# A change to a kernel

A Trainium2 kernel in Tile. Each change is traced through the code before it is run; then its result is given, and at the end why.

## The inputs

From the reference program:

~~~python
D_MODEL = 1024
BATCH = 1
SEQ = 512
DEPTH = 1
GRID_W = 64
CTX_LEN = 256
HEAD_DIM = 64
A_HEADS = 4
A_KV_HEADS = 2
A_WIDTH = A_HEADS * HEAD_DIM
A_KV_WIDTH = A_KV_HEADS * HEAD_DIM
HY_WIDTH = 256
HY_ORDER = 2
HY_IN = (HY_ORDER + 1) * HY_WIDTH
HY_BANDS = 16
HY_EMB_DIM = 1 + 2 * HY_BANDS
HY_HIDDEN = 64
HY_FILTER_CH = 2 * HY_ORDER * HY_WIDTH
HY_FAST_DECAY = 0.3
HY_SLOW_DECAY = 1.5
HY_TARGET = 1e-2
D_HEADS = 4
D_VALUE_DIM = 2 * HEAD_DIM
D_WIDTH = D_HEADS * D_VALUE_DIM
D_QK_WIDTH = D_HEADS * 2 * HEAD_DIM
MIX_WIDTH = A_WIDTH + HY_WIDTH + D_WIDTH
IN_SPLITS = (A_WIDTH, A_WIDTH + A_KV_WIDTH, A_WIDTH + 2 * A_KV_WIDTH, A_WIDTH + 2 * A_KV_WIDTH + HY_IN, A_WIDTH + 2 * A_KV_WIDTH + HY_IN + D_QK_WIDTH, A_WIDTH + 2 * A_KV_WIDTH + HY_IN + 2 * D_QK_WIDTH)
IN_WIDTH = A_WIDTH + 2 * A_KV_WIDTH + HY_IN + 2 * D_QK_WIDTH + D_WIDTH
D_FF = 2816
ROPE_THETA = 10000.0
Q_BLOCK = 128
EPS = 1e-6
kernel_name = 'hybrid_parallel_heads_flow_block'
~~~

The reference program's inputs, by name, type and shape:

~~~text
x: float32 [1, 512, 1024]
c: float32 [1, 1024]
ctx: float32 [1, 256, 1024]
c_ctx: float32 [1024]
norm1_g: float32 [1, 1024]
norm2_g: float32 [1, 1024]
w_mod: float32 [1, 1024, 6144]
b_mod: float32 [1, 6144]
w_in: float32 [1, 1024, 2816]
qn_a: float32 [1, 64]
kn_a: float32 [1, 64]
qn_d: float32 [1, 64]
kn_d: float32 [1, 64]
lam_q1: float32 [1, 64]
lam_k1: float32 [1, 64]
lam_q2: float32 [1, 64]
lam_k2: float32 [1, 64]
hy_conv_w: float32 [1, 3, 768]
hy_conv_b: float32 [1, 768]
hy_fw1: float32 [1, 33, 64]
hy_fb1: float32 [1, 64]
hy_fw2: float32 [1, 64, 64]
hy_fb2: float32 [1, 64]
hy_fw3: float32 [1, 64, 1024]
hy_fb3: float32 [1, 1024]
hy_freq: float32 [1, 64]
hy_bias: float32 [1, 2, 256]
g_out: float32 [1, 1024]
w_out: float32 [1, 1024, 1024]
w_up: float32 [1, 1024, 5632]
ffn_conv_w: float32 [1, 3, 2816]
ffn_conv_b: float32 [1, 2816]
w_down: float32 [1, 2816, 1024]
~~~

## The kernel

This version passes the check below. Parts that the changes do not touch are left out, as marked.

~~~python
import math
import numpy as np
import concourse.bass as bass
import concourse.tile as tile
from concourse import mybir
F32 = mybir.dt.float32
F32R = mybir.dt.float32r
AF = mybir.ActivationFunctionType
ALU = mybir.AluOpType
AX = mybir.AxisListType
PSUM = bass.MemoryType.PSUM
NOSYNC = mybir.DependencyInfo(mybir.DependencyClass.NoSync, mybir.DependencyReason.DATA)
P = 128
POOL_COMBINE = lambda tt: True
WO_LO = "ppppvvvv"
D_C, D_T, D_V = 1, 3, 5
LATE = 16
WO_AT = (24, 26, 28)
TAIL = (2, 0, 0, 0, 0, 0, 7, 0, 0, 2)
EVAC_A = lambda c, hh: True
D = 1024
T = 512
TC = 256
NK = D // P
FF = 2816
NFF = FF // P
EPS = 1e-6
LAM_INIT = 0.8 - 0.6 * math.exp(-0.3 * 0)
QK_SCALE = 64 ** -0.5
C_C, C_CC, C_N1, C_N2, C_HW, C_HB, C_GO, C_BM, C_FB1, C_FB2, C_FREQ, C_LAM, C_BS, NCOL = (
    0, 8, 16, 24, 32, 50, 56, 64, 96, 97, 98, 99, 103, 119)
def block_kernel(tc, x, ctxt, small, ffs, wmod1, wmod2, whyd, wqkvd, woutd, wupd, wdownd,
                 fw1d, fw2d, fw3d, hbiasd, gains, identd, zTd, decayd, dftd, coefd, roped, out, dbg=None):
    nc = tc.nc
    V, S, G, T_ = nc.vector, nc.scalar, nc.gpsimd, nc.tensor
    dma = nc.sync.dma_start
    def pool(name, bufs=1, side="left", space=None):
        kw = dict(name=name, bufs=bufs, reuse_waits="tile")
        if space is not None:
            kw["space"] = space
        else:
            kw["side"] = side
        cm = tc.tile_pool(**kw)
        p = cm.__enter__()
        p_close[id(p)] = cm
        return p
    p_close = {}
    def close(p):
        p_close.pop(id(p)).__exit__(None, None, None)
    def f(ap):
        return ap.bitcast(F32)
    def hi_of(dst, src, eng):
        if eng == "a":
            return S.copy(dst, src)
        elif eng == "v":
            V.tensor_copy(dst, src)
        else:
            G.tensor_scalar(dst, src, 1.0, 0.0, ALU.mult, ALU.add)
    def lo_of(dst, src, hi, eng):
        e = V if eng == "v" else G
        return e.tensor_tensor(dst, src, f(hi), ALU.subtract)
    def mm3(o, ah, al, bh, bl, start, stop):
        i0 = T_.matmul(o, ah, bh, start=start, stop=False)
        T_.matmul(o, ah, bl, start=False, stop=False)
        return i0, T_.matmul(o, al, bh, start=False, stop=stop)
    class Bank:
        def __init__(self, tile_):
            self.t, self.last = tile_, None
        def mm3(self, o, ah, al, bh, bl, stop):
            i0, i1 = mm3(o, ah, al, bh, bl, self.last is None, stop)
            if self.last is not None:
                tc.add_manual_dep(i0.ins, self.last.ins.name, NOSYNC, reason="order in the bank")
            self.last = i1
    cst = pool("cst")
    wp = pool("wp")
# ... lines 76 to 80 left out
    def pa(name):
        return psB.tile([P, 512], F32, tag="a", bufs=3, name=name)
    def pt(name):
        return psB.tile([P, 512], F32, tag="t", bufs=3, name=name)
    def pp(name):
        return psB.tile([P, 512], F32, tag="p", bufs=2, name=name)
    def big(name, shape=(P, 1024)):
        t = tmp.tile([P, 1024], F32, tag="b", bufs=4, name=name)
        return t
    class Stream:
        def __init__(self, pl, units, heng, leng, rb=3, hb=2, tag="w", rpl=None):
            self.pl, self.units, self.heng, self.leng = pl, units, heng, leng
            self.rb, self.hb, self.tag = rb, hb, tag
            self.rpl, self.rtag = (rpl, "wr") if rpl is not None else (pl, tag + "r")
            self.raw, self.split = {}, {}
        def load(self, i):
            if i < len(self.units) and i not in self.raw:
                r = self.rpl.tile([P, 1024], F32, tag=self.rtag, bufs=self.rb, name=f"{self.tag}r{i}")
                dma(r, self.units[i])
                self.raw[i] = r
        def prep(self, i):
            if i < len(self.units) and i not in self.split:
                self.load(i)
                r = self.raw[i]
                h = self.pl.tile([P, 1024], F32R, tag=self.tag + "h", bufs=self.hb, name=f"{self.tag}h{i}")
                l = self.pl.tile([P, 1024], F32R, tag=self.tag + "l", bufs=self.hb, name=f"{self.tag}l{i}")
                hi_of(h, r, self.heng(i))
                lo_of(l, r, h, self.leng(i))
                self.split[i] = (h, l)
        def get(self, i, ahead=None):
            a = self.hb if ahead is None else ahead
            for j in range(i, i + a):
                self.prep(j)
            for j in range(i + a, i + a + self.rb - 1):
                self.load(j)
            return self.split[i]
    fil = pool("fil", side="right")
    fil1 = pool("fil1", side="right")
    smA = fil1.tile([NCOL, P], F32, name="smA")
    dma(smA, small)
    ident = cst.tile([P, P], F32, name="ident")
    dma(ident, identd)
    zT = fil1.tile([33, T], F32, name="zT")
    dma(zT, zTd)
    fw1 = fil1.tile([33, 64], F32, name="fw1")
    dma(fw1, fw1d)
    rowt = [fil.tile([2, 512], F32, tag="rows", bufs=1, name=f"rows{n}") for n in range(3)]
    mraw = {}
    def mod1_load(*units):
        for i in units:
            mraw[i] = raw1.tile([P, 1024], F32, tag="r", bufs=7, name=f"mraw{i}")
            ins = dma(mraw[i], wmod1[i])
        return ins
    def mod1_spare(i, pl, nm, shape):
        r = pl.tile(shape, F32, tag=nm, bufs=1, name=f"mraw{i}")
        r2 = r.rearrange("p a c -> p (a c)")
        for j in range(r2.shape[1] // 1024):
            mraw[i + j] = r2[:, j * 1024:(j + 1) * 1024]
            dma(mraw[i + j], wmod1[i + j])
    mod1_load(4)
    fw2 = fil1.tile([P, 64], F32, name="fw2")
# ... lines 142 to 144 left out
    fw3 = fil1.tile([65, 1024], F32, name="fw3")
    dma(fw3, fw3d)
    mod1_load(6)
    decay = fil1.tile([P, 4, 256], F32, name="decay")
    dma(decay, decayd.rearrange("(a p) c -> p a c", p=P))
    hbias = fil.tile([1, 512], F32, name="hbias")
# ... lines 151 to 153 left out
    ones = cst.tile([P, P], F32, name="ones")
    V.memset(ones, 1.0)
    epsc = cst.tile([P, 1], F32, name="epsc")
    V.memset(epsc, EPS)
    mhalf = cst.tile([P, 64], F32, name="mhalf")
    V.memset(mhalf, -0.5)
    def rstd_of(o, ss, n, k):
        G.tensor_scalar(o, ss, 1.0 / n, EPS, ALU.mult, ALU.add)
        G.tensor_tensor(o, o, mhalf[:, :k], ALU.pow)
    cols = cst.tile([P, NCOL], F32, name="cols")
    t0 = pt("smAT")
    T_.transpose(t0[:, :NCOL], smA, ident[:NCOL, :NCOL])
    V.tensor_copy(cols, t0[:, :NCOL])
    sv = cst.tile([P, 16], F32, name="sv")
    S.activation(sv, cols[:, C_C:C_C + 16], AF.Silu)
    scol = cst.tile([P, 8, 2], F32, name="scol")
    for v in range(2):
        V.tensor_copy(scol[:, :, v], sv[:, 8 * v:8 * v + 8])
    TWO_PI = 2.0 * math.pi
# ... lines 173 to 175 left out
    MAGIC = 1.5 * 2.0 ** 23
    PI_LO = 3.1415925
    def ftmp(name):
        return fil.tile([P, 512], F32, tag="tmp", bufs=9, name=name)
    def sin_layer(dst, ps, bcol, name):
        ar, kk = ftmp(name + "a")[:, :256], ftmp(name + "k")[:, :256]
        V.tensor_scalar(ar, ps, cols[:, bcol:bcol + 1], cols[:, C_FREQ:C_FREQ + 1], ALU.add, ALU.mult)
        V.tensor_scalar(kk, ar, 1.0 / TWO_PI, MAGIC, ALU.mult, ALU.add)
        V.tensor_scalar(kk, kk, -MAGIC, None, ALU.add)
        for cw in (CW1, CW2, CW3):
            V.scalar_tensor_tensor(ar, kk, -cw, ar, ALU.mult, ALU.add)
        ins = V.tensor_scalar(ar, ar, PI_LO, -PI_LO, ALU.min, ALU.max)
        for o, i in dst:
            S.activation(o, ar[i], AF.Sin)
        return ins
    mps = pp("modc")
    def mod1_columns(n):
        for i in range(4):
            c = 8 + 8 * n + 2 * i
            T_.matmul(mps[:, c:c + 2], rowt[n][:, i * P:(i + 1) * P], ident[0:2, 0:2], start=True, stop=True)
    def mod1_steps():
        for n in range(3):
            t0 = pt(f"mod{n}")
            for k in range(8):
                w = mraw[4 + 4 * n + k // 2]
                T_.matmul(t0[0:2], scol[:, k], w[:, (k % 2) * 512:(k % 2 + 1) * 512], start=k == 0, stop=k == 7)
                if k == 1 and n:
                    mod1_columns(n - 1)
                if k == 7:
                    S.copy(rowt[n], t0[0:2])
                yield
    macc = [raw1.tile([P, 512], F32, name=f"mac{v}") for v in range(2)]
    def shift_step(u):
        for k in (2 * u, 2 * u + 1):
            r = mraw[u][:, (k % 2) * 512:(k % 2 + 1) * 512]
            for v in range(2):
                w = sv[:, 8 * v + k:8 * v + k + 1]
                if k == 0:
                    V.tensor_scalar(macc[v], r, w, None, ALU.mult)
                else:
                    ins = V.scalar_tensor_tensor(macc[v], r, w, macc[v], ALU.mult, ALU.add)
        return ins
    def shift_sums():
        for i in range(4):
            for v in range(2):
                T_.matmul(mps[:, 2 * i + v:2 * i + v + 1], macc[v][:, i * P:(i + 1) * P], ones[:, 0:1],
                          start=True, stop=True)
    mod1_run = mod1_steps()
    def mod1(n):
        for _ in range(n):
            next(mod1_run, None)
    dft = {}
    names = ("ce", "se", "co", "so", "ceT", "seT")
    def load_dft(g):
        pl, tg, bf = (raw1, "r", 7) if g < 2 else (wp, "wr", 3)
        stage = pl.tile([P, 1024], F32, tag=tg, bufs=bf, name=f"dft_{g}")
        st = stage.rearrange("p (m a f) -> p m a f", m=2, a=2)
        dma(st, dftd[2 * g:2 * g + 2].rearrange("m (a p) f -> p m a f", p=P))
        h = dfp.tile([P, 2, 2, 256], F32R, name=f"dfh{g}")
        l = dfp.tile([P, 2, 2, 256], F32R, name=f"dfl{g}")
        hi_of(h, st, "a")
        lo_of(l, st, h, "p")
        for j in range(2):
            dft[names[2 * g + j]] = (h[:, j], l[:, j])
    ss = cst.tile([P, 6], F32, name="ss1")
    sx = cst.tile([P, 2, 6], F32, name="sx1")
    rs = cst.tile([P, 6], F32, name="rs1")
    xn = {}
    def normalise(a):
        xo = big(f"xo{a}")
        dma(xo, x[a * P:(a + 1) * P, :] if a < 4 else ctxt[(a - 4) * P:(a - 3) * P, :])
        for j in range(2):
            junk = ftmp(f"xs{a}{j}") if a < 4 else hm_of(f"xs{a}{j}")
            S.activation(junk, xo[:, j * 512:(j + 1) * 512], AF.Square, accum_out=sx[:, j, a:a + 1])
        G.tensor_tensor(ss[:, a:a + 1], sx[:, 0, a:a + 1], sx[:, 1, a:a + 1], ALU.add)
        rstd_of(rs[:, a:a + 1], ss[:, a:a + 1], D, 1)
        G.tensor_scalar(xo, xo, rs[:, a:a + 1], 0.0, ALU.mult, ALU.add)
        xn[a] = xo
    A14 = dfp.tile([P, 5, 512], F32, name="A14")
    A2 = dfp.tile([P, 4, 512], F32, name="A2")
    coef = dfp.tile([P, 4, 6], F32, name="coef")
    rn = dfp.tile([P, 512], F32, name="rn")
    last = [None] * 6
    fold = {"s": {}, "d": {}}
    def fold_of(kind, i):
        src = sd[:, :, "sd".index(kind)]
        for nm, op, e in (("p", ALU.add, V), ("m", ALU.subtract, G if i else V)):
            o = ftmp(f"fp{kind}{nm}{i}")
            e.tensor_tensor(o, src[:, i], src[:, i + 2], op)
            h = fop.tile([P, 512], F32R, tag=f"fh{nm}{i}", bufs=1, name=f"fh{kind}{nm}{i}")
            l = fop.tile([P, 512], F32R, tag=f"fl{nm}{i}", bufs=1, name=f"fl{kind}{nm}{i}")
            last[0] = hi_of(h, o, "a")
            last[1] = lo_of(l, o, h, "v" if kind == "s" or nm == "p" else "p")
            fold[kind][nm, i] = (h, l)
    def transform(o, mat, m, src, parts=(1, 0)):
        mh, ml = dft[mat]
        for i in parts:
            h, l = src(i)
            mm3(o, mh[:, i, m * P:(m + 1) * P], ml[:, i, m * P:(m + 1) * P], h, l, i == 1, i == 0)
    spec = {}
    def spectrum(kind, mt, parts=(1, 0)):
# ... lines 277 to 292 left out
    def transposed(grp, dh, dl, v, hm_tile):
        n = len(grp) * P
        for k in range(NK):
            t0 = pt(f"xT{v}{k}")
            for j, a in enumerate(grp):
                T_.transpose(t0[:, j * P:(j + 1) * P], xn[a][:, k * P:(k + 1) * P], ident)
            hm = hm_tile(f"hm{v}{k}")
            if k % 2:
                last[2] = V.tensor_scalar(hm[:, :n], t0[:, :n], gs1[:, v, k:k + 1], modc[:, k, v:v + 1], ALU.mult, ALU.add)
            else:
                S.activation(hm[:, :n], t0[:, :n], AF.Identity, scale=gs1[:, v, k:k + 1], bias=modc[:, k, v:v + 1])
            last[3] = hi_of(dh[:, k], hm[:, :n], "a")
            last[4 + k % 2] = lo_of(dl[:, k], hm[:, :n], dh[:, k], "p" if k % 2 else "v")
            yield
    order = tc.manual_schedule(engines={mybir.EngineType.PE})
    order.__enter__()
    lower, upper = slice(0, 64), slice(64, P)
    t0 = pa("f1")
    for h_, sl in ((0, lower), (1, upper)):
        T_.matmul(t0[sl, :256], fw1, zT[:, h_ * 256:(h_ + 1) * 256], start=True, stop=True)
    h1 = fil1.tile([P, 256], F32, name="h1")
    sin_layer([(h1, slice(0, P))], t0[:, :256], C_FB1, "s1")
    mod1(2)
    h2 = fil1.tile([65, T], F32, name="h2")
    V.memset(h2[64:65], 1.0)
    t0 = pa("f2")
    for sl in (lower, upper):
        T_.matmul(t0[sl, :256], fw2[sl], h1[sl], start=True, stop=True)
    ins = sin_layer([(h2[0:64, :256], lower), (h2[0:64, 256:], upper)], t0[:, :256], C_FB2, "s2")
    mod1(4)
# ... lines 323 to 330 left out
    sd = fil.tile([P, 4, 2, 512], F32, name="sd")
    hf0 = fil.tile([P, 512], F32, name="hf0")
    l1 = pp("l1")
    hsum = {}
    def filter_part(a):
        hf, habs = [], []
        for d in range(2):
            t0 = pa(f"f3_{a}{d}")
            T_.matmul(t0, h2[:, a * P:(a + 1) * P], fw3[:, d * 512:(d + 1) * 512], start=True, stop=True)
            hf.append(hf0 if a == 0 and d == 0 else ftmp(f"hf{a}{d}"))
            V.tensor_tensor(hf[d].rearrange("p (o c) -> p o c", o=2), t0.rearrange("p (o c) -> p o c", o=2),
                            decay[:, a:a + 1, :].broadcast_to([P, 2, 256]), ALU.mult)
# ... lines 343 to 349 left out
    def filter_norm(n):
        T_.matmul(l1, ones, hsum[aorder[n]], start=n == 0, stop=n == 3)
    for n, a in enumerate(aorder):
        filter_part(a)
        if n < 3:
# ... lines 355 to 371 left out
    nrm = fil.tile([P, 512], F32, name="nrm")
    S.activation(nrm, l1, AF.Identity, bias=epsc)
    with tc.issue_after(last[0].ins):
        for a in (0, 1):
            normalise(a)
        mod1_load(12, 13)
        for a in (2, 3):
            normalise(a)
    loaded = mod1_load(14, 15)
    spectrum("s", 0, (1,))
# ... lines 382 to 398 left out
    modc = cst.tile([P, 16, 2], F32, name="modc")
    mv = mps[:, :32].rearrange("p (i v) -> p i v", v=2)
    V.tensor_tensor(modc, mv, cols[:, C_BS:C_BS + 16].unsqueeze(2).broadcast_to([P, 16, 2]), ALU.add)
    gs1 = cst.tile([P, 2, 8], F32, name="gs1")
# ... lines 403 to 406 left out
    hTh = hTp.tile([P, NK, T], F32R, name="hTh")
    hTl = hTp.tile([P, NK, T], F32R, name="hTl")
    hm_of = lambda name: tmp.tile([P, 512], F32, tag="hm", bufs=2, name=name)
    tr = transposed((0, 1, 2, 3), hTh, hTl, 0, ftmp)
    for n in range(NK):
        next(tr)
        if n in (1, 3, 5):
            spectrum("d", (n + 1) // 2)
    order.__exit__(None, None, None)
    hT_end = last[3], last[5]
    with tc.issue_after(last[2].ins):
# ... lines 418 to 421 left out
    cTh = cTp.tile([P, NK, TC], F32R, name="cTh")
    cTl = cTp.tile([P, NK, TC], F32R, name="cTl")
    hyp = pool("hyp", side="right")
    yhn = qk.tile([P, 4, 256], F32, tag="yhn", bufs=1, name="yhn")
    pmh = hyp.tile([P, 4, 256], F32R, tag="pmh", bufs=1, name="pmh1")
    pml = hyp.tile([P, 4, 256], F32R, tag="pml", bufs=1, name="pml1")
    xg = [hyp.tile([P, 4, 256], F32, name=f"xg{i}") for i in range(2)]
# ... lines 429 to 431 left out
    for u in range(6):
        wh, wl = shy.get(u)
        if u == 2:
            load_dft(2)
        wh, wl = (w.rearrange("p (k c) -> p k c", k=NK) for w in (wh, wl))
        part, ct = u // 2, u % 2
        o = pa(f"hy{u}")
        for k in range(NK):
            mm3(o, wh[:, k], wl[:, k], hTh[:, k], hTl[:, k], k == 0, k == NK - 1)
        ut = hyp.tile([P, T], F32, tag="ut", bufs=2, name=f"ut{u}")
# ... lines 442 to 445 left out
        fo = hyp.tile([P, T], F32, tag="fo", bufs=1, name=f"ufo{u}")
# ... lines 447 to 453 left out
        t0 = pt(f"hyT{u}")
# ... lines 455 to 469 left out
    def conv(order, pmh, pml):
        oc = slice(order * 256, (order + 1) * 256)
        PM = {"P": Bank(pp(f"P{order}")), "M": Bank(pp(f"M{order}"))}
        for mt in range(4):
# ... lines 474 to 480 left out
            t1 = hyp.tile([P, 2, 256], F32, tag="t1", bufs=2, name=f"t1{order}{mt}")
            t2 = hyp.tile([P, 2, 256], F32, tag="t2", bufs=2, name=f"t2{order}{mt}")
# ... lines 483 to 486 left out
            yh_ = hyp.tile([P, 2, 256], F32R, tag="yh", bufs=2, name=f"yh{order}{mt}")
            yl_ = hyp.tile([P, 2, 256], F32R, tag="yl", bufs=2, name=f"yl{order}{mt}")
# ... lines 489 to 496 left out
        ms = hyp.tile([P, 512], F32, tag="t1", bufs=2, name=f"ms{order}")
# ... lines 498 to 500 left out
        for a, op, e in ((0, ALU.add, V), (2, ALU.subtract, G)):
            t = hyp.tile([P, 512], F32, tag="t2", bufs=2, name=f"pm{order}{a}")
            V.tensor_tensor(t, PM["P"].t, ms, op)
# ... lines 504 to 506 left out
    pmh2 = hyp.tile([P, 4, 256], F32R, tag="pmh", bufs=1, name="pmh2")
    pml2 = hyp.tile([P, 4, 256], F32R, tag="pml", bufs=1, name="pml2")
    fl = lambda t, a: t[:, a:a + 2].rearrange("p a c -> p (a c)")
    for a, op in ((0, ALU.add), (2, ALU.subtract)):
        t = hyp.tile([P, 512], F32, tag="t2", bufs=2, name=f"zf{a}")
# ... lines 512 to 515 left out
    ssh = cst.tile([P, 4], F32, name="ssh")
    for a in range(4):
        t = hyp.tile([P, 512], F32, tag="t1", bufs=2, name=f"yhsq{a}")
        S.activation(t[:, :256], yhn[:, a], AF.Square, accum_out=ssh[:, a:a + 1])
    rsh = cst.tile([P, 4], F32, name="rsh")
# ... lines 521 to 528 left out
    qd = qk.tile([P, 4, 512], F32, tag="qd", bufs=1, name="qd")
    qa = qk.tile([P, 4, 256], F32, tag="qa", bufs=1, name="qa")
    kd = [vy.tile([P, 6, 256], F32, tag=f"kd{i}", bufs=1, name=f"kd{i}") for i in range(2)]
    ka = vy.tile([P, 6, P], F32, name="ka")
    gbc = tmp.tile([P, 4, 64], F32, name="gbc")
    for i in range(4):
        dma(gbc[:, i, :], gains[i:i + 1, :].broadcast_to([P, 64]))
    rope = tmp.tile([P, 2, 4, 64], F32, name="rope")
    dma(rope, roped.rearrange("s (a p) d -> p s a d", p=P))
    def tables(i):
        a = tmp.tile([P, 4, 64], F32, tag="cg", bufs=2, name=f"cg{i}")
        b = tmp.tile([P, 4, 64], F32, tag="sg", bufs=2, name=f"sg{i}")
        gb = gbc[:, i:i + 1, :].broadcast_to([P, 4, 64])
        with tc.issue_after(hT_end[1].ins):
            G.tensor_tensor(a, rope[:, 0], gb, ALU.mult)
            G.tensor_tensor(b, rope[:, 1], gb, ALU.mult)
        return a, b
    QADD = G
    def y_tile(name):
        return yp.tile([P, 2, T], F32R, tag="y", bufs=8, name=name)
    def rows_of(t, n):
        return t.rearrange("p a c -> p (a c)")[:, :n]
    def stack_q(name, tiles, ps, early, res):
        t0 = ps("qT" + name)
        for tt in range(4):
            T_.transpose(t0[:, tt * P:(tt + 1) * P], tiles(tt), ident)
        if early:
            qhl, qs = y_tile("qhl" + name), y_tile("qs" + name)
        else:
            qhl = att.tile([P, 2, T], F32R, tag="qhl", bufs=1, name="qhl" + name)
            qs = att.tile([P, 2, T], F32R, tag="qs", bufs=2, name="qs" + name)
        qh, ql = qhl[:, 0], qhl[:, 1]
        hi_of(qh, t0, "a")
        yield
        lo_of(ql, t0, qh, "v")
        dma(f(qs[0:64, 0]), f(qh[0:64]))
        dma(f(qs[64:P, 0]), f(ql[0:64]))
# ... lines 566 to 569 left out
    def stack_k(name, tiles, ps, early, res):
        if early:
            kh, kl, *ks = (rows_of(y_tile(f"{n}{name}"), 768) for n in ("kh", "kl", "ks0", "ks1"))
        else:
            kh = att.tile([P, 768], F32R, tag="kh", bufs=1, name="kh" + name)
            kl = att.tile([P, 768], F32R, tag="kl", bufs=2, name="kl" + name)
            ks = att.tile([P, 2, 768], F32R, tag="ks", bufs=2, name="ks" + name)
            ks = [ks[:, 0], ks[:, 1]]
        for half in range(2):
            t0 = ps(f"kT{half}" + name)
            for i in range(3):
                T_.transpose(t0[:, i * P:(i + 1) * P], tiles(3 * half + i), ident)
            sl = slice(half * 384, half * 384 + 384)
            hi_of(kh[:, sl], t0[:, :384], "a")
            yield
            lo_of(kl[:, sl], t0[:, :384], kh[:, sl], "v")
            if half:
                for j in range(2):
                    for half in range(2):
                        dma(f(ks[j][64 * half:64 * half + 64]), f(kh[64 * j:64 * j + 64]))
                res["k"] = ks, kl
            yield
    jobs = [("d", h) for h in range(4)] + [("a", b) for b in range(2)]
    prepared = [{} for _ in jobs]
    def prepare(i, ps, early=False):
        kind, h = jobs[i]
        if kind == "d":
            yield from stack_q(f"d{h}", lambda tt: qd[:, tt, h * P:(h + 1) * P], ps, early, prepared[i])
            yield from stack_k(f"d{h}", lambda kt: kd[h // 2][:, kt, (h % 2) * P:(h % 2 + 1) * P], ps, early, prepared[i])
        else:
            yield from stack_q(f"a{h}", lambda tt: qa[:, tt, h * P:(h + 1) * P], ps, early, prepared[i])
            if h == 0:
                yield from stack_k("a", lambda kt: ka[:, kt], ps, early, prepared[i])
            else:
                prepared[i]["k"] = prepared[i - 1]["k"]
    nlam = cst.tile([P, 1], F32, name="nlam")
    lp = cst.tile([P, 4], F32, name="lp")
    V.tensor_tensor(lp[:, 0:1], cols[:, C_LAM:C_LAM + 1], cols[:, C_LAM + 1:C_LAM + 2], ALU.mult)
    V.tensor_tensor(lp[:, 1:2], cols[:, C_LAM + 2:C_LAM + 3], cols[:, C_LAM + 3:C_LAM + 4], ALU.mult)
    t0 = pt("lamps")
    T_.matmul(t0[:, :2], ones, lp[:, 0:2], start=True, stop=True)
    V.tensor_copy(lp[:, 0:2], t0[:, :2])
    V.memset(lp[:, 2:4], math.e)
# ... lines 613 to 617 left out
    mcol = cst.tile([P, 4, 8], F32, name="mcol")
    m2s = {"n": 0, "pl": m2, "end": 3 * NK}
    def mod2_step():
        if "due" in m2s:
# ... lines 622 to 625 left out
        m2s["n"] = n + 1
        g, k = n // NK, n % NK
        r = m2s["pl"].tile([P, D], F32, tag="mr", bufs=2, name=f"mraw{g}{k}")
        dma(r, wmod2[g, k])
        if k == 0:
            m2s["a"] = m2s["pl"].tile([P, D], F32, tag="ma", bufs=1, name=f"macc{g}")
            V.tensor_scalar(m2s["a"], r, sv[:, 0:1], None, ALU.mult)
        else:
            V.scalar_tensor_tensor(m2s["a"], r, sv[:, k:k + 1], m2s["a"], ALU.mult, ALU.add)
        if k == NK - 1:
            def due(a=m2s["a"]):
                t0 = m2s["ps"](f"mc{g}")
                for i in range(NK):
                    T_.matmul(t0[:, 2 * i:2 * i + 2], a[:, i * P:(i + 1) * P], ones[:, 0:2], start=True, stop=True)
                V.tensor_tensor(mcol[:, g], t0[:, 0:16:2], cols[:, C_BM + 8 * g:C_BM + 8 * g + 8], ALU.add)
            m2s["due"] = due
    m2s["ps"] = pt
# ... lines 643 to 647 left out
    for ci, ch in enumerate(corder):
# ... lines 649 to 654 left out
        for u in range(2):
            for _ in range(MOD2[ci]):
                mod2_step()
            wh, wl = squ.get(2 * ci + u)
            wh, wl = (w.rearrange("p (k c) -> p k c", k=4) for w in (wh, wl))
            for b, bank in enumerate(banks):
                th, tl = (hTh, hTl) if b < 2 else (cTh, cTl)
                for j in range(2):
                    tt = (2 * b + j) if b < 2 else j
                    sl = slice(tt * P, (tt + 1) * P)
                    for kk in range(4):
                        k = 4 * u + kk
                        bank.mm3(bank.t[:, j * 256:(j + 1) * 256], th[:, k, sl], tl[:, k, sl], wh[:, kk], wl[:, kk],
                                 j == 1 and k == NK - 1)
        for b, bank in enumerate(banks):
            bank = bank.t
# ... lines 671 to 674 left out
            if ch in (0, 1, 2, 3, 4, 5):
# ... lines 676 to 679 left out
                src = bv[:, :, :ngr, :]
                if ti not in tabs:
                    tabs[ti] = tables(ti)
                t512 = lambda nm: big(f"{nm}{ch}{b}")[:, :2 * ngr * 64].rearrange("p (j g d) -> p j g d", j=2, g=ngr)
                sq = t512("sq")
                S.activation(sq, src, AF.Square)
                s8 = tmp.tile([P, 2, ngr], F32, tag="s8", bufs=2, name=f"s8{ch}{b}")
                V.tensor_reduce(s8, sq, AX.X, ALU.add)
                r8 = tmp.tile([P, 2, ngr], F32, tag="r8", bufs=2, name=f"r8{ch}{b}")
# ... lines 689 to 713 left out
            if ch == 5:
                if b == 0:
                    for i in range(2):
                        t = vy.tile([P, 6, P], F32, name=f"va{i}")
                        G.memset(t, 0.0)
                        Vt.append(t)
                for i in range(2):
                    cs = slice(128 + 64 * i, 192 + 64 * i)
                    S.copy(Vt[i][:, kt0:kt0 + 2, 64 * i:64 * i + 64], b2[:, :, cs])
            if ch >= 6:
                if b == 0:
                    Vt += [vy.tile([P, 6, P], F32, tag=f"vd{ch}{i}", bufs=1, name=f"vd{ch}{i}") for i in range(2)]
                for i in range(2):
                    t = Vt[2 + 2 * (ch - 6) + i]
                    cs = slice(i * P, (i + 1) * P)
                    hi_of(t[:, kt0:kt0 + 2, :], b2[:, :, cs], "v" if i else "a")
    while m2s["n"] < m2s["end"] or "due" in m2s:
        mod2_step()
    close(m2)
# ... lines 733 to 736 left out
    psC = pool("psC", space=PSUM)
    att = pool("att")
    def ps_y(name):
        return psC.tile([P, 512], F32, tag="y", bufs=1, name=name)
    def ps_t(name):
        return psC.tile([P, 512], F32, tag="t", bufs=3, name=name)
    def ps_s(name):
        return psC.tile([P, 1024], F32, tag="s", bufs=2, name=name)
    def scores(name, qs, ks, kl, j, tt):
        s = ps_s("s" + name)
        ql = qs[:, j, tt * P:(tt + 1) * P]
        hr = slice(64 * j, 64 * j + 64)
        for c0, c1 in ((0, 512), (512, 768)):
            T_.matmul(s[:, c0:c1], ql, ks[j][:, c0:c1], start=True, stop=False)
            T_.matmul(s[:, c0:c1], qs[hr, j, tt * P:(tt + 1) * P], kl[hr, c0:c1], start=False, stop=True)
        return s
    def exp_of(name, s, stat):
        mx = att.tile([P, 1], F32, tag="mx", bufs=4, name="mx" + name)
        V.tensor_reduce(mx, s[:, :768], AX.X, ALU.max, negate=True)
        p_ = att.tile([P, 768], F32, tag="p", bufs=8, name="p" + name)
        S.activation(p_, s[:, :768], AF.Exp, bias=mx, scale=1.0, accum_out=stat)
        return p_
    va_split = []
    def split_va():
        for j in range(2):
            t = vy.tile([P, 2, 6, P], F32R, tag=f"kd{j}", bufs=1, name=f"vas{j}")
            hi_of(t[:, 0], Vt[j], "a")
            yield
            lo_of(t[:, 1], Vt[j], t[:, 0], "p")
            va_split.append(t)
            yield
    def at_tiles(m, kind, name):
        at = att.tile([P, 6, 256], F32R if kind == "a" else F32, tag="at", bufs=3, name="at" + name)
        if kind == "d":
            return at, None
        return at, [vy.tile([P, 3, 256], F32R, tag=f"vd{6 + m % 2}{i}", bufs=1, name=f"al{i}{name}") for i in range(2)]
    def natural(name, ysb):
        t0 = ps_t("yn" + name)
        for tt in range(4):
            T_.transpose(t0[:, tt * P:(tt + 1) * P], ysb[:, tt * P:(tt + 1) * P], ident)
        return t0
    def y3(name):
        return att.tile([P, 512], F32, tag="y3", bufs=3, name=name)
    Y = [None] * 8
    def y_out(slot, name, yn, rev=False):
        t0 = ps_t("yT" + name)
        for tt in range(4):
            T_.transpose(t0[:, tt * P:(tt + 1) * P], yn(tt), ident)
        yt = y_tile(f"Y{slot}")
        gc = cols[:, C_GO + slot:C_GO + slot + 1]
        parts = ((slice(0, 256), yt[:, 0, :256], yt[:, 1, :256]),
                 (slice(256, 512), yt[:, 0, 256:][:, ::-1], yt[:, 1, 256:][:, ::-1])) if rev else \
            ((slice(0, 512), yt[:, 0], yt[:, 1]),)
        for sl, h, l in parts:
            S.activation(h, t0[:, sl], AF.Copy, scale=gc)
        yield
        for sl, h, l in parts:
            V.scalar_tensor_tensor(l, t0[:, sl], gc, f(h), ALU.mult, ALU.subtract)
        Y[slot] = yt
        yield
    def finish_d(h, yps, rr):
# ... lines 798 to 806 left out
        s4 = att.tile([P, 3, 4], F32, tag="s4", bufs=2, name=f"s4d{h}")
# ... lines 808 to 817 left out
    sta = att.tile([P, 4, 4], F32, name="sta")
    rra = att.tile([P, 4, 4], F32, name="rra")
    sa = att.tile([P, 3, 4], F32, name="sa")
    yna = {}
    def finish_a(b, yps):
# ... lines 823 to 828 left out
        yn = att.tile([P, 4, 2, 64], F32, name=f"yna{b}")
# ... lines 830 to 847 left out
    steps = []
    for i, (kind, h) in enumerate(jobs):
        if kind == "d":
            steps += [(i, kind, h, tt, None) for tt in range(4)]
# ... lines 852 to 854 left out
    def front(n, jj):
        i, kind, h, tt, j = steps[n]
        qs, (ks, kl) = prepared[i]["q"], prepared[i]["k"]
        nm = f"{kind}{h}{tt}{j}{jj}"
        if kind == "a":
            if jj:
                return lambda: []
            s = scores(nm, qs, ks, kl, j, tt)
            return lambda: [exp_of(nm, s, sta[:, tt, 2 * h + j:2 * h + j + 1])]
        if tt == 0 and jj == 0:
            state["st", i] = att.tile([P, 4, 2], F32, tag="st", bufs=2, name=f"std{h}")
            state["rr", i] = att.tile([P, 4, 2], F32, tag="rr", bufs=3, name=f"rrd{h}")
        st = state["st", i]
        s = scores(nm, qs, ks, kl, jj, tt)
        return lambda: [exp_of(nm, s, st[:, tt, jj:jj + 1])]
    def combine(n, pj):
        i, kind, h, tt, j = steps[n]
# ... lines 872 to 876 left out
        ml = att.tile([P, 1], F32, tag="ml", bufs=4, name=f"ml{nm}")
# ... lines 878 to 883 left out
    def transposes(n, p_, hh):
        i, kind, h, tt, j = steps[n]
        nm = f"{kind}{h}{tt}{j}{hh}"
        if tt % 2 == 0 and hh == 0:
            state["at", n // 2] = at_tiles(n // 2, kind, nm)
        at, al = state["at", n // 2]
        sl = slice((tt % 2) * P, (tt % 2 + 1) * P)
        t0 = ps_t("T" + nm)
        for i in range(3):
            T_.transpose(t0[:, i * P:(i + 1) * P], p_[:, (3 * hh + i) * P:(3 * hh + i + 1) * P], ident)
        tv = t0[:, :384].rearrange("p (i q) -> p i q", i=3)
        hi = at[:, 3 * hh:3 * hh + 3, sl]
        hi_of(hi, tv, "a")
        if al:
            later.append(lambda: lo_of(al[hh][:, :, sl], tv, hi, "v"))
    def values(n):
        i, kind, h, tt, j = steps[n]
        hf_ = tt // 2
        at, al = state["at", n // 2]
        if ("y", i) not in state:
            state["y", i] = ps_y(f"y{kind}{h}")
        yps = state["y", i]
        o = yps[:, hf_ * 256:(hf_ + 1) * 256]
        for kt in range(3 * (tt % 2), 3 * (tt % 2) + 3):
            if kind == "d":
                T_.matmul(o, Vt[2 + h][:, kt], at[:, kt], start=kt == 0, stop=kt == 5)
            else:
                v = va_split[j]
                state["last"] = mm3(o, v[:, 0, kt], v[:, 1, kt], at[:, kt], al[kt // 3][:, kt % 3],
                                    j == 0 and kt == 0, j == 1 and kt == 5)[1]
        if tt % 2 and hf_ == 1 and j != 0:
            start(finish_d(h, yps, state["rr", i]) if kind == "d" else finish_a(h, yps))
    running = []
    later = []
    waiting = {}
    def start(g):
        running.append(g)
    def advance():
        for g in list(running):
            try:
                next(g)
            except StopIteration:
                running.remove(g)
    wo = {}
    po = {}
    korder = (4, 5, 6, 7, 2, 3, 0, 1)
    def wo_unit(n_):
        r = wp.tile([P, D], F32, tag="wr", bufs=3, name=f"or{n_}")
        dma(r, woutd[n_])
        if n_ in (2, 7):
            pl, tg, bf = wx, "x", 1
        elif n_ in (3, 4):
            pl, tg, bf = dp, "o", 2
        else:
            pl, tg, bf = wp, "w", 2
        h = pl.tile([P, D], F32R, tag=tg + "h", bufs=bf, name=f"oh{n_}")
        l = pl.tile([P, D], F32R, tag=tg + "l", bufs=bf, name=f"ol{n_}")
        hi_of(h, r, "a")
        lo_of(l, r, h, WO_LO[n_])
        wo[n_] = h.rearrange("p (k c) -> p k c", k=2), l.rearrange("p (k c) -> p k c", k=2)
    def po_of(tt, n):
        return po[tt // 2, n][:, (tt % 2) * 512:(tt % 2 + 1) * 512]
    def accumulate(tt, n, i0, i1):
        if (tt // 2, n) not in po:
            po[tt // 2, n] = ps_s(f"o{tt}{n}")
        sl = slice(tt * P, (tt + 1) * P)
        for i in range(i0, i1):
            wh, wl = wo[4 * n + i // 2]
            y = Y[korder[i]]
            mm3(po_of(tt, n), y[:, 0, sl], y[:, 1, sl], wh[:, i % 2], wl[:, i % 2], i == 0, i == 7)
    held = {}
    n = 0
    on = lambda d: 0 <= n - d < len(steps)
    E_ = mybir.EngineType
    order = tc.manual_schedule(engines={E_.PE, E_.DVE, E_.Activation})
    order.__enter__()
    while n < len(steps) + D_V:
        if n in WO_AT:
            wo_unit(WO_AT.index(n))
        if n in (0, 4, 8, 12, 18):
            start(prepare((0, 4, 8, 12, 18).index(n) + 1, ps_t))
        if n == 13:
            start(split_va())
        if n in (6, 7):
            b = n - 6
            start(y_out(2 + b, f"h{b}", lambda tt, b=b: yhn[:, tt, b * P:(b + 1) * P], rev=True))
        late = n >= LATE
        if late:
            if on(D_T):
                for hh in range(2):
                    transposes(n - D_T, held[n - D_T][0], hh)
                held.pop(n - D_T)
            if n - 1 in waiting:
                held[n - 1] = waiting.pop(n - 1)()
            if on(D_C):
                combine(n - D_C, held[n - D_C])
            while later:
                later.pop(0)()
            advance()
# ... lines 983 to 1001 left out
    for cnt in TAIL:
        for tt, i in fill[:cnt]:
            accumulate(tt, 0, i, i + 1)
        del fill[:cnt]
        advance()
    while running:
        advance()
    for tt, i in fill:
        accumulate(tt, 0, i, i + 1)
    order.__exit__(None, None, None)
    gs2 = cst.tile([P, 8], F32, name="gs2")
    V.scalar_tensor_tensor(gs2, mcol[:, 2], 1.0, cols[:, C_N2:C_N2 + 8], ALU.add, ALU.mult)
    close(att)
    close(vy)
    x1p = pool("x1p")
    h2p = pool("h2p")
    up_ = pool("up")
    dp = pool("dp")
    x1 = x1p.tile([P, 4, D], F32, name="x1")
    h2h = h2p.tile([P, NK, T], F32R, name="h2h")
    h2l = h2p.tile([P, NK, T], F32R, name="h2l")
    for n_ in range(3, 8):
        wo_unit(n_)
    for tt in range(4):
        dma(x1[:, tt], x[tt * P:(tt + 1) * P, :])
    mrow = x1p.tile([P, D], F32, name="mrow")
    def spread(i, pst):
        for n in range(2):
            t0 = pst(f"mr{i}{n}")
            for k in range(4):
                src = mcol[:, 3 * i, 4 * n + k:4 * n + k + 1].broadcast_to([P, P])
                T_.transpose(t0[:, k * P:(k + 1) * P], src, ident)
            S.copy(mrow[:, n * 512:(n + 1) * 512], t0)
    spread(0, ps_t)
    ss2 = cst.tile([P, 3, 4], F32, name="ss2")
    rs2 = cst.tile([P, 4], F32, name="rs2")
    xn2 = {}
    def project(tt, n, i0=0):
        accumulate(tt, n, i0, 8)
        o, ns = po_of(tt, n), slice(n * 512, (n + 1) * 512)
        t = dp.tile([P, 512], F32, tag="ot", bufs=2, name=f"ot{tt}{n}")
        V.tensor_tensor(t, o, mrow[:, ns], ALU.mult)
        V.tensor_tensor(x1[:, tt, ns], x1[:, tt, ns], t, ALU.add)
        S.activation(t, x1[:, tt, ns], AF.Square, accum_out=ss2[:, n, tt:tt + 1])
        if n:
            V.tensor_tensor(ss2[:, 2, tt:tt + 1], ss2[:, 0, tt:tt + 1], ss2[:, 1, tt:tt + 1], ALU.add)
            rstd_of(rs2[:, tt:tt + 1], ss2[:, 2, tt:tt + 1], D, 1)
            xo = dp.tile([P, D], F32, tag="xo2", bufs=2, name=f"xo2{tt}")
            S.activation(xo[:, :512], x1[:, tt, :512], AF.Copy, scale=rs2[:, tt:tt + 1])
            V.tensor_scalar(xo[:, 512:], x1[:, tt, 512:], rs2[:, tt:tt + 1], None, ALU.mult)
            xn2[tt] = xo
    def modulate2(pair):
        hs = slice(pair * 256, pair * 256 + 256)
        for k in range(NK):
            t0 = ps_t(f"xT2{pair}{k}")[:, :256]
            for j in range(2):
                T_.transpose(t0[:, j * P:(j + 1) * P], xn2[2 * pair + j][:, k * P:(k + 1) * P], ident)
            hm = dp.tile([P, 256], F32, tag="hm2", bufs=2, name=f"hm2{pair}{k}")
            V.tensor_scalar(hm, t0, gs2[:, k:k + 1], mcol[:, 1, k:k + 1], ALU.mult, ALU.add)
            hi_of(h2h[:, k, hs], hm, "a")
            lo_of(h2l[:, k, hs], hm, h2h[:, k, hs], "v")
    HB = 4
    su = Stream(up_, [wupd[i] for i in range(2 * NFF)], lambda i: "a", lambda i: "p" if i < 4 else "v", rb=3, hb=HB, tag="u", rpl=wp)
    def pair_of(i):
        if i % 2:
            return ps_t(f"ua{i}"), ps_t(f"uv{i}")
        t = ps_s(f"u{i}")
        return t[:, :512], t[:, 512:]
    def up(i, w_, o, sl):
        wh, wl = (w.rearrange("p (k c) -> p k c", k=NK) for w in su.get(2 * i + w_, 3))
        for k in range(NK):
            mm3(o[:, sl], wh[:, k], wl[:, k], h2h[:, k, sl], h2l[:, k, sl], k == 0, k == NK - 1)
    for tt in range(4):
        project(tt, 0, 6)
    project(0, 1)
    project(1, 1)
    modulate2(0)
    project(2, 1)
    project(3, 1)
    halves = {}
    for i in range(2):
        halves[i] = pair_of(i)
        for w_ in range(2):
            up(i, w_, halves[i][w_], slice(0, 256))
    modulate2(1)
    close(dp)
    close(wx)
    close(yp)
    close(qk)
    ep = pool("ep")
    smB = ep.tile([88, P], F32, name="smB")
    dma(smB, ffs)
    fcol = ep.tile([P, 88], F32, name="fcol")
    gT = ep.tile([P, NFF, T], F32, name="gT")
    t0 = ps_y("smBT")
    T_.transpose(t0[:, :88], smB, ident[:88, :88])
    V.tensor_copy(fcol, t0[:, :88])
    m2s["pl"], m2s["ps"], m2s["end"] = ep, ps_y, 4 * NK
    for i in range(NFF):
        if 2 <= i < 20 and i % 2 == 0:
            mod2_step()
        if i == 20:
            spread(1, ps_y)
        oa, ov = halves[i] if i < 2 else pair_of(i)
        for w_, o in enumerate((oa, ov)):
            up(i, w_, o, slice(256, 512) if i < 2 else slice(0, 512))
        wc = lambda j: fcol[:, 22 * j + i:22 * j + i + 1]
        t = ep.tile([P, T], F32, tag="ga", bufs=2, name=f"ga{i}")
        S.activation(t, oa, AF.Identity, bias=wc(3), scale=wc(1))
        V.scalar_tensor_tensor(t[:, 1:], oa[:, :-1], wc(0), t[:, 1:], ALU.mult, ALU.add)
        V.scalar_tensor_tensor(t[:, :-1], oa[:, 1:], wc(2), t[:, :-1], ALU.mult, ALU.add)
        ge = ep.tile([P, T], F32, tag="ge", bufs=2, name=f"ge{i}")
        S.activation(ge, t, AF.Gelu_apprx_tanh)
        V.tensor_tensor(gT[:, i], ge, ov, ALU.mult)
    close(psC)
    psF = pool("psF", space=PSUM)
    acc = [psF.tile([P, 512], F32, name=f"dn{i}") for i in range(8)]
    sd = Stream(up_, [wdownd[i] for i in range(NFF)], lambda i: "a", lambda i: "v", rb=3, hb=HB, tag="u", rpl=wp)
    gs = {}
    def gsplit(k):
        if k not in gs:
            gh = ep.tile([P, T], F32R, tag="gh", bufs=HB, name=f"gh{k}")
            gl = ep.tile([P, T], F32R, tag="gl", bufs=HB, name=f"gl{k}")
            hi_of(gh, gT[:, k], "a")
            lo_of(gl, gT[:, k], gh, "v")
            gs[k] = (gh, gl)
        return gs[k]
    def down(k, tt, n):
        wh, wl = sd.get(k, 3 if k < NFF - 4 else 1)
        gh, gl = gsplit(k)
        sl = slice(tt * P, (tt + 1) * P)
        ns = slice(n * 512, (n + 1) * 512)
        mm3(acc[2 * tt + n], gh[:, sl], gl[:, sl], wh[:, ns], wl[:, ns], k == 0, k == NFF - 1)
    LAST = 4
    for k in range(NFF - LAST):
        for tt in range(4):
# ... lines 1138 to 1142 left out
    for tt in range(4):
        for n in range(2):
            for k in range(NFF - LAST, NFF):
                down(k, tt, n)
            ns = slice(n * 512, (n + 1) * 512)
            t = ep.tile([P, T], F32, tag="ga", bufs=2, name=f"fo{tt}{n}")
            V.tensor_tensor(t, acc[2 * tt + n], mrow[:, ns], ALU.mult)
# ... lines 1150 to 1194 left out
def _constants():
    f4 = np.float32
    n = 512
    order = np.concatenate([np.arange(256), np.arange(511, 255, -1)])
    pos = np.arange(n, dtype=f4)
    t = (pos / f4(n - 1))[:, None]
# ... lines 1201 to 1203 left out
    z = np.concatenate([t, np.cos(bw.astype(np.float64)), -np.sin(bw.astype(np.float64))], axis=-1).astype(f4)
    zT = z[order].T
    max_decay, min_decay = math.log(1e-2) / 0.3, math.log(1e-2) / 1.5
    deltas = np.linspace(min_decay, max_decay, 256, dtype=f4)
    decay = np.exp((-t * np.abs(deltas)).astype(np.float64)).astype(f4)[order]
    tt = (2 * np.arange(256) + 1)[:, None].astype(np.float64)
    j = np.arange(256)[None].astype(np.float64)
# ... lines 1211 to 1220 left out
    cl = np.tile(np.arange(64, dtype=f4), 8)
# ... lines 1222 to 1224 left out
    rope = np.stack([np.repeat(cs, 2, axis=1), np.stack([sn, -sn], axis=-1).reshape(512, 64)]).astype(f4)
    ident = np.eye(128, dtype=f4)
    return [np.ascontiguousarray(a.astype(f4)) for a in (ident, zT, decay, dft, coef, rope)]
def kernel(**inputs):
    import concourse.bacc as bacc
# ... lines 1230 to 1232 left out
    for n, a in enumerate(_lay_out(inputs)):
        arrays[f"in{n}_dram"] = a
        args.append(nc.dram_tensor(f"in{n}_dram", a.shape, F32, kind="ExternalInput").ap())
    o = nc.dram_tensor("out_dram", (T, D), F32, kind="ExternalOutput").ap()
# ... lines 1237 to 1241 left out
~~~

## The check

Each version is built for the chip and then run in the instruction-level simulator with its race detector on. The run must end, and the outputs must be finite and agree with the reference within bounds. A version can fail by a data race, a semaphore race, a deadlock, NaN or inf, wrong values, a read of memory that it has not written, or a refusal by the build. The simulator fills memory that was never written with NaN and refuses most reads of bytes that still belong to an earlier tile. Tile gives a tile its slot at its first write; tiles of one tag take their slots in the order in which the code first writes them, while other ready work may be reordered; a deadlock over slots is found when the kernel is built. The race detector takes semaphore waits and drains, with what follows from them, as order. Queue order serves between TensorE's matmuls and transposes, except in the row-tile case below; on another engine it does not order a compute instruction's write after an earlier compute instruction's read, whatever the distance. It also counts as data races, when nothing orders them, two engines on one PSUM bank and 32-partition quadrant, reads included; two matmuls from different row tiles of one tiling mode into one bank and quadrant; and two Pool instructions in which different Q7 cores both read or both write the same 16 partitions, the cores being counted from each operand's start partition. A wait on an engine's compute instruction covers its earlier compute instructions. Most reads of SBUF or PSUM bytes last written under another tensor's name are refused, padding included.

## Change 1, to the kernel above

~~~diff
--- before.py
+++ after.py
@@ -15,6 +15,8 @@
 WO_LO = "ppppvvvv"
 D_C, D_T, D_V = 1, 3, 5
 LATE = 16
+UP_AT, UP_AHEAD, UP_NEXT = 6, 3, 5
+UP_LAG = 2
 WO_AT = (24, 26, 28)
 TAIL = (2, 0, 0, 0, 0, 0, 7, 0, 0, 2)
 EVAC_A = lambda c, hh: True
@@ -942,10 +944,14 @@
         lo_of(l, r, h, WO_LO[n_])
         wo[n_] = h.rearrange("p (k c) -> p k c", k=2), l.rearrange("p (k c) -> p k c", k=2)
     def po_of(tt, n):
-        return po[tt // 2, n][:, (tt % 2) * 512:(tt % 2 + 1) * 512]
+        if (tt, n) not in po:
+            if (tt, n) in ((0, 1), (1, 1)):
+                po[tt, n] = (ps_y, ps_t)[tt](f"o{tt}{n}")
+            else:
+                o = ps_s(f"o{tt}{n}")
+                po[tt, n], po[tt + 1, n] = o[:, :512], o[:, 512:]
+        return po[tt, n]
     def accumulate(tt, n, i0, i1):
-        if (tt // 2, n) not in po:
-            po[tt // 2, n] = ps_s(f"o{tt}{n}")
         sl = slice(tt * P, (tt + 1) * P)
         for i in range(i0, i1):
             wh, wl = wo[4 * n + i // 2]
@@ -1036,8 +1042,7 @@
     ss2 = cst.tile([P, 3, 4], F32, name="ss2")
     rs2 = cst.tile([P, 4], F32, name="rs2")
     xn2 = {}
-    def project(tt, n, i0=0):
-        accumulate(tt, n, i0, 8)
+    def project(tt, n):
         o, ns = po_of(tt, n), slice(n * 512, (n + 1) * 512)
         t = dp.tile([P, 512], F32, tag="ot", bufs=2, name=f"ot{tt}{n}")
         V.tensor_tensor(t, o, mrow[:, ns], ALU.mult)
@@ -1046,20 +1051,21 @@
         if n:
             V.tensor_tensor(ss2[:, 2, tt:tt + 1], ss2[:, 0, tt:tt + 1], ss2[:, 1, tt:tt + 1], ALU.add)
             rstd_of(rs2[:, tt:tt + 1], ss2[:, 2, tt:tt + 1], D, 1)
+    def normalise(pair):
+        for tt in (2 * pair, 2 * pair + 1):
             xo = dp.tile([P, D], F32, tag="xo2", bufs=2, name=f"xo2{tt}")
             S.activation(xo[:, :512], x1[:, tt, :512], AF.Copy, scale=rs2[:, tt:tt + 1])
             V.tensor_scalar(xo[:, 512:], x1[:, tt, 512:], rs2[:, tt:tt + 1], None, ALU.mult)
             xn2[tt] = xo
-    def modulate2(pair):
+    def modulate2(pair, k):
         hs = slice(pair * 256, pair * 256 + 256)
-        for k in range(NK):
-            t0 = ps_t(f"xT2{pair}{k}")[:, :256]
-            for j in range(2):
-                T_.transpose(t0[:, j * P:(j + 1) * P], xn2[2 * pair + j][:, k * P:(k + 1) * P], ident)
-            hm = dp.tile([P, 256], F32, tag="hm2", bufs=2, name=f"hm2{pair}{k}")
-            V.tensor_scalar(hm, t0, gs2[:, k:k + 1], mcol[:, 1, k:k + 1], ALU.mult, ALU.add)
-            hi_of(h2h[:, k, hs], hm, "a")
-            lo_of(h2l[:, k, hs], hm, h2h[:, k, hs], "v")
+        t0 = ps_t(f"xT2{pair}{k}")[:, :256]
+        for j in range(2):
+            T_.transpose(t0[:, j * P:(j + 1) * P], xn2[2 * pair + j][:, k * P:(k + 1) * P], ident)
+        hm = dp.tile([P, 256], F32, tag="hm2", bufs=2, name=f"hm2{pair}{k}")
+        V.tensor_scalar(hm, t0, gs2[:, k:k + 1], mcol[:, 1, k:k + 1], ALU.mult, ALU.add)
+        hi_of(h2h[:, k, hs], hm, "a")
+        lo_of(h2l[:, k, hs], hm, h2h[:, k, hs], "v")
     HB = 4
     su = Stream(up_, [wupd[i] for i in range(2 * NFF)], lambda i: "a", lambda i: "p" if i < 4 else "v", rb=3, hb=HB, tag="u", rpl=wp)
     def pair_of(i):
@@ -1067,23 +1073,46 @@
             return ps_t(f"ua{i}"), ps_t(f"uv{i}")
         t = ps_s(f"u{i}")
         return t[:, :512], t[:, 512:]
-    def up(i, w_, o, sl):
+    def up(i, w_, o, sl, ks=range(NK)):
         wh, wl = (w.rearrange("p (k c) -> p k c", k=NK) for w in su.get(2 * i + w_, 3))
+        for k in ks:
+            mm3(o[:, sl], wh[:, k], wl[:, k], h2h[:, k, sl], h2l[:, k, sl], k == 0, k == NK - 1)
+    order = tc.manual_schedule(engines={E_.PE})
+    order.__enter__()
+    for tt in range(4):
+        accumulate(tt, 0, 6, 8)
+        project(tt, 0)
+    for tt in range(3):
+        accumulate(tt, 1, 0, 8)
+        project(tt, 1)
+    halves = {0: pair_of(0)}
+    normalise(0)
+    k2 = 0
+    for i in range(8):
+        accumulate(3, 1, i, i + 1)
+        if i >= UP_AT:
+            modulate2(0, k2)
+            k2 += 1
+    project(3, 1)
+    halves[1] = pair_of(2)
+    for pair in range(2):
+        hs = slice(pair * 256, pair * 256 + 256)
+        k3 = 0
         for k in range(NK):
-            mm3(o[:, sl], wh[:, k], wl[:, k], h2h[:, k, sl], h2l[:, k, sl], k == 0, k == NK - 1)
-    for tt in range(4):
-        project(tt, 0, 6)
-    project(0, 1)
-    project(1, 1)
-    modulate2(0)
-    project(2, 1)
-    project(3, 1)
-    halves = {}
-    for i in range(2):
-        halves[i] = pair_of(i)
-        for w_ in range(2):
-            up(i, w_, halves[i][w_], slice(0, 256))
-    modulate2(1)
+            while k2 < min(k + UP_AHEAD, NK):
+                modulate2(pair, k2)
+                k2 += 1
+            for i in range(2):
+                ks = (k,) if i == 0 or k > UP_LAG else () if k < UP_LAG else range(UP_LAG + 1)
+                for w_ in range(2):
+                    up(i, w_, halves[i][w_], hs, ks)
+            if pair == 0 and k >= UP_NEXT:
+                if not k3:
+                    normalise(1)
+                modulate2(1, k3)
+                k3 += 1
+        k2 = k3
+    order.__exit__(None, None, None)
     close(dp)
     close(wx)
     close(yp)
@@ -1103,8 +1132,9 @@
         if i == 20:
             spread(1, ps_y)
         oa, ov = halves[i] if i < 2 else pair_of(i)
-        for w_, o in enumerate((oa, ov)):
-            up(i, w_, o, slice(256, 512) if i < 2 else slice(0, 512))
+        if i >= 2:
+            for w_, o in enumerate((oa, ov)):
+                up(i, w_, o, slice(0, T))
         wc = lambda j: fcol[:, 22 * j + i:22 * j + i + 1]
         t = ep.tile([P, T], F32, tag="ga", bufs=2, name=f"ga{i}")
         S.activation(t, oa, AF.Identity, bias=wc(3), scale=wc(1))
~~~

### Trace

1. Hunks in order.
- Constants: `UP_AT, UP_AHEAD, UP_NEXT = 6, 3, 5`, `UP_LAG = 2`.
- `po_of` now allocates: (0,1) from `ps_y` (tag y, 1 slot), (1,1) from `ps_t` (tag t, 3 slots), all others in pairs from `ps_s` (tag s, 2 slots of 2 banks).
- `project` loses its `accumulate` call.
- New `normalise(pair)` holds the `xo2` writes (2 slots).
- `modulate2(pair, k)` does one k: tags t and hm2, `h2h`/`h2l[:, k, hs]`.
- `up` takes `ks`. A PE-only `manual_schedule` interleaves accumulate, modulate2 and up. `halves` is now `pair_of(0)` and `pair_of(2)`, both on tag s.
- The FFN loop skips `up` for i < 2.

2. Keys of `po_of`. Is each pair first requested at an even tt? The building of `fill` is left out. Its use `accumulate(tt, 0, i, i + 1)` is printed; `TAIL` sums to 11. A first call at (0,0) fills (0,0) and (1,0); (2,0) fills (2,0) and (3,0). A first call at an odd tt would pair the wrong keys, and the order is in lines not printed, so the verdict cannot rest on it. For n=1: (0,1) is y, (1,1) is t, (2,1) fills (2,1) and (3,1). `up` slices `o[:, sl]` of a 512-column half, one bank each, so every matmul output stays within a bank.

3. Accumulation coverage of the output projection. `accumulate(tt, 0, 6, 8)` equals the old `project(tt, 0, 6)`. For n=1, tt 0..2 run i 0..7. tt=3 runs i=0..7 singly, with start at `i == 0` and stop at `i == 7`. Between them come transposes into t tiles, which are other banks. Bank (3,1) is the upper bank of tile o21, and the start there clears only that bank's bits; the Trainium skill, "PSUM — Partial Sum Buffer", gives the zero region as the one 2 KiB bank holding the output. Sums are intact.

4. modulate2 counting. i=6,7 give (0,0),(0,1), so k2=2. Pair 0: k=0 raises k2 to 3 and emits (0,2); k=1 emits (0,3); k=5 reaches min(8,8)=8 and emits (0,7). k=5,6,7 also emit (1,0),(1,1),(1,2), with `normalise(1)` first since k3=0. Then `k2 = k3` = 3. Pair 1: k=0 needs k2<3, nothing; k=1 emits (1,3); k=5 emits (1,7). All 16 pieces are written once, each at least two k ahead of the `up` that reads `h2h[:, k, hs]`.

5. `ks` for i=1: k=0,1 give `()`; k=2 gives range(3); k=3..7 give `(k,)`. For i=0 it is always `(k,)`. Each group sees k=0..7 in order with start at 0 and stop at 7. Pair 0 writes columns 0:256 and finishes at k=7 before pair 1's `start` at k=0 into columns 256:512 of the same bank. That start clears bits, not data, and the pair 0 group is closed. The FFN loop reads `oa`, `ov` over all 512 columns after both halves, so no unwritten column is read.

6. Tag s slots (2). Order of first writes: o00, o20, o21, u0, u2(halves[1]). o21 needs o00 released: its readers are project(0,0) and project(1,0), traced earlier and dependent only on earlier PE work. u0 is first written at pair 0, k=0, and needs o20 released by project(2,0) and project(3,0), also earlier. halves[1] is first written at k=2 and needs o21 released by project(3,1), whose matmuls precede it on PE. In the FFN loop `pair_of(2)` needs u0 released by i=0's reads, which need only finished matmuls. The name `u2` is then used twice for two tiles of one tag; the Trainium skill does not say whether a repeated tile name matters, so this remains a residual risk at the build.

7. Tags y and t. o01 on y needs the last attention `yps` released by `finish_a`, run out in `while running`. `smBT` then needs o01 released by project(0,1). On t: mr00, mr01, o11, then xT2 tiles in turn. o11 is released by project(1,1) before xT2 (0,1) needs a slot; each xT2 tile is freed by its `V.tensor_scalar`, which waits only on its own transposes and an hm2 slot. The old long-lived t pair of halves[1] is gone, which eases the tag.

8. Tag xo2 (2 slots). `normalise(0)` reads `rs2[:, 0:2]`, written in project(0,1), project(1,1). `normalise(1)` reads `rs2[:, 2:4]`, written by project(2,1), project(3,1) before it. Its tiles need xo20 and xo21 released; the last readers are the transposes of (0,7), emitted at the top of k=5, before `normalise(1)` at the bottom of k=5. The PE order has (0,7) before (1,0), so the cycle does not form. The redefined `normalise` shadows the first one only after its uses.

9. Stream `su`, tags uh and ul with hb=4. Units 0..3 are live through both pairs. At pair 0, k=0: get(0,3) preps 0,1,2; get(1,3) preps 1,2,3. i=1 calls `up` with `ks=()` but `su.get` still runs: get(2,3) preps 4, get(3,3) preps 5. So uh4 and uh5 are traced at k=0 and need the slots of units 0 and 1, whose last readers are at pair 1, k=7. Could this block? The old code also traced prep 4, 5 while units 0, 1 still had reads after `modulate2(1)`, but what closes it is the scope: `manual_schedule(engines={E_.PE})` fixes PE alone. The ACT copy and the subtract wait for a slot while other ready ACT, DVE and Pool work is reordered past them, and nothing in the PE sequence reads unit 4 until i=2.

10. Tag wr (3 slots, shared with `wo_unit`). Order: or3..or7, ur0... Loads reach unit 7: get(3,3) loads 6,7. ur4, ur5 stay held until uh4, uh5 get slots, ur6 takes the third, ur7 waits. No `wr` tile needed inside the scheduled block comes later than ur3 in tag order. The wo units: oh5 needs oh0 freed, oh6 needs oh1 (korder i 0..3, done), oh7 needs oh2 (i 4,5, done). oh3, oh4 fill dp's two slots. All are met before n=1 accumulation.

11. PSUM engines. o21's lower bank is read by DVE in project(2,1) while PE writes its upper bank; different banks. Space is unchanged: y 1 + t 3 + s 4 = 8 banks. No new SBUF tile is added; dp closes after its last use.

12. Weighing. No certain fault appears. The riskiest new access is the first write of halves[1] into o21's slot at k=2, closed by `project(3, 1)` preceding it, followed by the xo2 reuse, closed by (0,7) preceding `normalise(1)`. Residual risks are a slot deadlock from the stalled preps 4 and 5, the repeated name `u2`, and the unprinted `fill` order. The forecast is a pass.

Verdict before the run: it passes the check (chance of passing: 73 in 100).

### Result

The version passed the check.

## Why change 1 passed

A near version deadlocked:

~~~text
DeadlockException: Deadlock detected!
Tile smBT_5012 (needed by I-5013, InstMatmult from kernel.py::1124) is waiting for a slot of tag 'y' of pool 'psC' (bufs=1); all of that tag's slots are held by uv1_4663.
Tile u4_5173 (needed by I-5180, InstMatmult from kernel.py::64) is waiting for a slot of tag 's' of pool 'psC' (bufs=2); all of that tag's slots are held by u0_4610, u2_5033.
Tile ua5_5241 (needed by I-5249, InstMatmult from kernel.py::64) is waiting for a slot of tag 't' of pool 'psC' (bufs=3); all of that tag's slots are held by ua1_4662, ua3_5101, uv3_5102.
[cut]
~~~

From that version to this one:

~~~diff
--- before.py
+++ after.py
@@ -17,4 +17,5 @@
 LATE = 16
 UP_AT, UP_AHEAD, UP_NEXT = 6, 3, 5
+UP_LAG = 2
 WO_AT = (24, 26, 28)
 TAIL = (2, 0, 0, 0, 0, 0, 7, 0, 0, 2)
@@ -1094,5 +1095,5 @@
             k2 += 1
     project(3, 1)
-    halves[1] = ps_t("ua1"), ps_y("uv1")
+    halves[1] = pair_of(2)
     for pair in range(2):
         hs = slice(pair * 256, pair * 256 + 256)
@@ -1103,6 +1104,7 @@
                 k2 += 1
             for i in range(2):
+                ks = (k,) if i == 0 or k > UP_LAG else () if k < UP_LAG else range(UP_LAG + 1)
                 for w_ in range(2):
-                    up(i, w_, halves[i][w_], hs, (k,))
+                    up(i, w_, halves[i][w_], hs, ks)
             if pair == 0 and k >= UP_NEXT:
                 if not k3:
~~~

The weak point was the second pair of accumulators, `halves[1]`, which stays live from its first matmul until the FFN loop reads it at i=1. The line `halves[1] = pair_of(2)` puts it on tag `s`, so tag `y` is free again once `project(0, 1)` has read `o01`.

The near version used `ps_y("uv1")`, which took the only `y` slot. The rule comes from the message and the code: `smBT` waits for tag `y` (bufs=1), held by `uv1_4663`. `uv1` is released only by `V.tensor_tensor(gT[:, i], ge, ov, ALU.mult)` at i=1. That reads `ge`, built from `wc(j)`, which are slices of `fcol`. `fcol` is copied out of `smBT`, so the cycle is closed. `u4` waits on `u0`, whose readers also need `fcol`, and `ua5` waits likewise, so both follow from the first wait.

In the passing version `halves[1]` takes the `s` slot of `o21`, released by `project(3, 1)`. That project's matmuls precede it in the fixed PE order. `UP_LAG` moves the first write to k=2, likely for timing; no run is shown that has `pair_of(2)` without it. The simulator pass settles nothing about the chip.

The trace in hindsight. Steps 6 and 7 decided it: `halves[1]` on tag `s` takes the slot freed through `project(3, 1)`, and `smBT` needs only `o01` released from `y`. Step 6 is false in one clause: the i=0 reads that release `u0` need more than finished matmuls, since `wc(j)` reads `fcol`, which needs `smBT` to get the `y` slot; step 7 supplies that slot. Step 4 overstates the lead: (0,0) and (0,1) are emitted just before the k loop, so they are fewer than two k ahead of their `up`, though still before it. Step 2 rested on the unprinted `fill` order, step 7 on the partly printed `finish_a`, and step 9 on an assumption that waiting preps 4 and 5 do not block other ready ACT, DVE and Pool work. The pass settles the three doubts of step 12 for this build: no slot deadlock from those preps, no refusal over the repeated name `u2`, and correct pairing of the `po` keys.

To carry over. When a reordering lengthens the life of a PSUM tile or moves it to another tag, list each later tile of that tag and check whether the holder's releasing reader depends on one of them, as `uv1` did on `smBT` through `fcol` with bufs=1.
